# A change to a kernel

A Trainium2 kernel in raw Bass. Each change is traced through the code before it is run; then its result is given, and at the end why.

## The inputs

From the reference program:

~~~python
D_MODEL = 2048
BATCH = 1
SEQ = 256
DEPTH = 1
N_MIXERS = 2
HEAD_DIM = 128
GDN_QK_HEADS = D_MODEL // HEAD_DIM
GDN_V_HEADS = 2 * GDN_QK_HEADS
GDN_CONV = 4
GDN_CHUNK = 64
GDN_DQK = GDN_QK_HEADS * HEAD_DIM
GDN_DV = GDN_V_HEADS * HEAD_DIM
GDN_CONV_CH = 2 * GDN_DQK + GDN_DV
GDN_IN = GDN_CONV_CH + GDN_DV + 2 * GDN_V_HEADS
NSA_Q_HEADS = D_MODEL // HEAD_DIM
NSA_KV_HEADS = NSA_Q_HEADS // 4
NSA_GROUP = NSA_Q_HEADS // NSA_KV_HEADS
N_BRANCH = 3
CMP_LEN = 32
CMP_STRIDE = 16
SLC_LEN = 64
SLC_TOP = 16
WINDOW = 512
NSA_QBLOCK = 64
NSA_DQ = NSA_Q_HEADS * HEAD_DIM
NSA_DKV = NSA_KV_HEADS * HEAD_DIM
NSA_IN = NSA_DQ + 6 * NSA_DKV + NSA_Q_HEADS * N_BRANCH
_FF_RAW = -(-8 * D_MODEL // 3)
D_FF = -(-_FF_RAW // 256) * 256
ROPE_THETA = 10000.0
POS_OFFSET_MAX = 32768
LN_EPS = 1e-5
NORM_EPS = 1e-6
ALPHA_DN = (2 * DEPTH) ** 0.25
BETA_DN = (8 * DEPTH) ** -0.25
CHUNK = 64
CONV_WIDTH = D_MODEL
CONV_K = 3
SSM_WIDTH = D_MODEL // 2
SSM_GROUP = 16
SSM_STATE = 64
def setup_inputs(seed=0):
    out = dict(first_inputs(seed))
    for name, value in second_inputs(seed + 1).items():
        if name != "x":
            out[name + "_2"] = value
    return out
def setup_inputs(seed=0):
    import zlib
    import numpy as np
    out = dict(_drawn_inputs(seed))
    spreads = {}
    factors = {'mod_b': 4.884,
     'ln_b': 3.617,
     'gdn_norm_w': 3.353,
     'norm_g_2': 5.887,
     'a_re_2': 64.0,
     'a_im_2': 64.0,
     'log_dt_2': 64.0,
     'b_re_2': 64.0,
     'b_im_2': 64.0,
     'c_re_2': 64.0,
     'c_im_2': 64.0,
     'b_glu_2': 200.0,
     'final_g_2': 22.039,
     'd_skip_2': 4.817,
     'w_glu_2': 7.005,
     'w_out_b_2': 4.262}
    for name, (base, spread) in spreads.items():
        noise = np.random.default_rng([zlib.crc32(name.encode()), seed]).standard_normal(out[name].shape)
        drawn = base * np.exp(spread * noise) if base else spread * noise
        out[name] = __import__('jax').numpy.asarray(drawn.astype(out[name].dtype))
    for name, factor in factors.items():
        out[name] = (out[name] * factor).astype(out[name].dtype)
    return out
~~~

## The kernel

This version passes the check below. Parts that the changes do not touch are left out, as marked.

~~~python
import math
from contextlib import ExitStack
import concourse.bass as bass
import concourse.mybir as mybir
F32 = mybir.dt.float32
F32R = mybir.dt.float32r
ALU = mybir.AluOpType
ACT = mybir.ActivationFunctionType
P = 128
T = 256
TT = T // P
D = 2048
KD = D // P
NH = 32
# ... lines 15 to 19 left out
KF = FF // P
# ... lines 21 to 31 left out
def order(*names):
    return {n: i + 1 for i, n in enumerate(names)}
# ... lines 34 to 44 left out
RING = 3
PAUSE = (3, 4, 23)
PIECES = ((0, 2), (2, 4), (4, 8), (8, 12), (12, 16))
# ... lines 48 to 50 left out
CK_FF = 40
CK_FB = CK_FF + 16
CK_FD = CK_FB + 24 * (KF // 4 - 1)
CK_HYB = CK_FD + 8
# ... lines 55 to 58 left out
CK_LAST = CK_TAIL + 3 * 28
CK_O = CK_LAST + 20
CK_END = CK_O + 32
AHEAD = 3
# ... lines 63 to 99 left out
def loads_order():
    def beside(first, until, *at):
        return [x for t in range(first, until) for x in [("mod", t)] + [("chunk", n) for n, m in at if m == t]]
    return [
        [("chunk", 0)] + beside(9, 18, (1, 9), (2, 10), (3, 11), (4, 14), (5, 15)),
        [("chunk", 6)] + beside(18, 26, (7, 18), (8, 19), (9, 19), (10, 22), (11, 23)),
        [("chunk", 12)] + beside(26, 32, (13, 26), (14, 27), (15, 28), (16, 31), (17, 31)),
# ... lines 107 to 110 left out
def build(nc, A, out):
    ctx = ExitStack()
    with ctx:
# ... lines 114 to 122 left out
        msk = {s: masks[:, i, :] for i, s in enumerate(LEVELS)}
# ... lines 124 to 139 left out
        arena = sb("arena", [P, ARENA])
# ... lines 141 to 195 left out
        late = [arena[:, n:n + 1024].rearrange("p (k n) -> p k n", n=512)
# ... lines 197 to 208 left out
        def split(name, off, n):
            return [over(f"{name}{p}", arena_at + 4 * (off + i * n * T), n, T) for i, p in enumerate("hl")]
# ... lines 211 to 215 left out
        o_s = [over("oh", x_at, NH, T), over("ol", arena_at, NH, T)]
        h_s = [over("hh", h_at, KD, T), over("hl", x_at, KD, T)]
        res = arena[:, A1:B1].rearrange("p (t n) -> p t n", t=TT)
        at[0] = 0
        hg_s = split("hg", 0, 4)
# ... lines 221 to 250 left out
        wh = [over(f"wh{i}", wr_at + 4096 * (4 + i) if i < RING else arena_at + 4 * wx_at, 2, 512) for i in range(4)]
        wl = [over(f"wl{i}", wr_at + 4096 * (7 + i) if i < RING else arena_at + 4 * (wx_at + 1024), 2, 512)
# ... lines 253 to 292 left out
        m_s = [over("mh", arena_at + 4 * ya_at, KD, T), over("ml", arena_at + 4 * m_at, KD, T)]
# ... lines 294 to 316 left out
        def halves(bank):
            return bank[:].rearrange("p (t n) -> p t n", t=TT)
        pg = [ctx.enter_context(nc.psum_tensor(f"pg{i}", [P, 1024], F32)) for i in range(2)]
        pd = [ctx.enter_context(nc.psum_tensor(f"pd{i}", [P, 1024], F32)) for i in range(2)]
# ... lines 321 to 367 left out
        s_bd = sem("s_bd")
        s_be = sem("s_be")
        s_fin = sem("s_fin")
        s_half = sem("s_half")
        s_mid = sem("s_mid")
# ... lines 373 to 379 left out
        s_lc = sem("s_lc")
        s_ck = sem("s_ck")
# ... lines 382 to 451 left out
        def _(sp):
# ... lines 453 to 487 left out
            def load(j, per, c, src):
                if isinstance(j, int) and c < 4:
                    sp.wait_ge(s_low, N_GDN + c + 1)
                sp.wait_ge(s_lc, j * per + (c + 1))
# ... lines 492 to 505 left out
            loads(0, 0, CK_FF, w_gu, 0, 8)
            loads(0, 0, CK_FF + 8, w_gu, FF, 8)
# ... lines 508 to 511 left out
            loads(0, 0, CK_FD - 24, w_gu, FF - 512, 8)
            loads(0, 0, CK_FD - 16, w_gu, 2 * FF - 512, 8)
            for i, (late, n) in enumerate(LAST_DOWN):
                for t in range(2):
                    k = KF - 8 + 4 * late + 2 * t
                    load(0, 0, CK_FD - 8 + 2 * i + t, w_down[:, k:k + 2, n * 512:(n + 1) * 512])
# ... lines 518 to 520 left out
            with sp.Fori(0, 4) as j:
                for g, col in enumerate((C_V, C_CG, C_ZA, C_BG)):
# ... lines 523 to 533 left out
            for g in range(4):
                loads(0, 0, CK_O + 8 * g, w_o, 512 * g, 8)
            for i, (t, half) in enumerate(((0, 0), (0, 1), (1, 1))):
# ... lines 537 to 541 left out
        def _(pool):
# ... lines 543 to 548 left out
            def late_load(i):
                k = 2 * i
                pool.dma_start(late[i], mod_w[:, k:k + 2, LATE * 128 + 512:LATE * 128 + 1024]).then_inc(s_lw[i], 16)
            def low(g, c):
                pool.wait_ge(s_hi, g * NCH + (c + 1))
                nc.gpsimd.tensor_tensor(wl[c % RING][:], wraw[c % 4], wh[c % RING][:].bitcast(F32), ALU.subtract)\
                    .then_inc(s_low, 1)
# ... lines 556 to 563 left out
            for c, v in enumerate((EPS, LN_EPS, LN_QSCALE, 1.0)):
# ... lines 565 to 579 left out
            def batch(it, last=False):
# ... lines 581 to 584 left out
                for t in range(1, 22):
                    if t == 5:
                        pool.wait_ge(s_v, it * len(VO) + VO["lm"])
                    low(it + 1, t + 2)
                    if last:
# ... lines 590 to 597 left out
                if not last:
                    for t in range(RING):
                        low(it + 2, t)
# ... lines 601 to 605 left out
            for t in range(21, NCH):
                low(0, t)
            for t in range(RING):
                low(1, t)
# ... lines 610 to 620 left out
            with nc.allow_non_contiguous_dma("small parameters"):
# ... lines 622 to 624 left out
                for c, nm in ((1, "im"), (0, "re")):
                    for g in range(2):
                        for i in range(4):
                            pool.wait_ge(s_ck, 4 + 8 * (1 - c) + 4 * g + i)
# ... lines 629 to 635 left out
                for c, nm in enumerate(("re", "im")):
                    for g in range(2):
                        pool.wait_ge(s_ck, 20 + 2 * c + g)
# ... lines 639 to 657 left out
            pool.wait_ge(s_ck, CK_FF + 4)
# ... lines 659 to 709 left out
            pool.wait_ge(s_ck, CK_LAST + 8 + 4)
            row_load(fg_row, A["final_g_2"], s_be)
        @block.tensor
        def _(pe):
# ... lines 714 to 737 left out
            for t, n in enumerate(V_ROWS):
# ... lines 739 to 762 left out
            pe.sem_inc(s_ck, 4)
            def gchunk(g, c):
# ... lines 765 to 773 left out
                bank, first, last = pg[grp % 2], kp == 0, kp == 7
                if first_g and grp == 2:
                    bank = pd[1]
                if grp == 2:
                    for t in range(TT):
                        for k in range(2):
                            for i, (x, w) in enumerate(((0, wh), (0, wl), (1, wh))):
                                m = nc.tensor.matmul(halves(bank)[:, t, :], h_s[x][:, 2 * kp + k, t * P:(t + 1) * P],
                                                     w[c % RING][:, k, :], skip_group_check=True,
                                                     start=(first and k == 0 and i == 0),
                                                     stop=(last and k == 1 and i == 2))
                        if last and t == 0 and not first_g:
# ... lines 786 to 788 left out
                for n in range(4):
                    if c == 0 and not first_g and n % 2 == 0:
                        pe.wait_ge(s_zo, 2 * g - 1 + n // 2)
                    for k in range(2):
                        for i, (w, x) in enumerate(((wh, 0), (wh, 1), (wl, 0))):
                            m = nc.tensor.matmul(bank[:, n * T:(n + 1) * T], w[c % RING][:, k, n * P:(n + 1) * P],
                                                 h_s[x][:, 2 * kp + k, :], skip_group_check=True,
                                                 start=(first and k == 0 and i == 0 and n % 2 == 0),
                                                 stop=(last and k == 1 and i == 2))
                m.then_inc(s_pk, 1)
            def ochunk(c):
# ... lines 800 to 805 left out
                for h in range(TT):
                    if c == 0:
                        pe.wait_ge(s_zo, 2 * NIT - 1 + h)
                    for k in range(2):
                        for i, (x, w) in enumerate(((0, wh), (0, wl), (1, wh))):
                            m = nc.tensor.matmul(halves(pg[g])[:, h, :], o_s[x][:, 2 * kp + k, h * P:(h + 1) * P],
                                                 w[c % RING][:, k, :], skip_group_check=True,
                                                 start=(kp == 0 and k == 0 and i == 0), stop=False)
                m.then_inc(s_pk, 1)
            def gate_flip_rows():
                pe.wait_ge(s_v0, V0["beta"])
                pe.wait_ge(s_a0, A0["decay"])
                for t, (row, w) in enumerate(((3, 0), (3, 1), (2, 0), (2, 1), (1, 0), (1, 1))):
                    m = tr(pd[0][:, 512 + t * NH:512 + (t + 1) * NH], gx[0:NH, row, w * P:(w + 1) * P])
                m.then_inc(s_p0, 1)
            def gate_sums(c):
                for k in range(4 * c, 4 * c + 4):
                    for i, (a, x) in enumerate(((0, 0), (0, 1), (1, 0))):
                        m = nc.tensor.matmul(pd[0][0:2 * NH, 512:512 + T], wb[a][:, k * 64:(k + 1) * 64], h_s[x][:, k, :],
                                             start=(k == 0 and i == 0), stop=(k == KD - 1 and i == 2),
                                             skip_group_check=True)
# ... lines 827 to 1009 left out
                    mod_flip(1)
                yield
                V("on")
                for c in range(TT):
                    for h in range(VH):
                        m = tr(pdv(1)[:, c, h], oz[:, c * VH + h, :])
                m.then_inc(s_ot, 1)
                yield
            def beside(steps, before, project, pause=PAUSE):
                project(0)
                next(steps)
                if before:
                    next(before)
                for c in range(1, NCH):
                    project(c)
                    if c not in pause:
                        next(steps)
                return steps
            steps = beside(delta(0), None, lambda c: gchunk(1, c), FIRST_PAUSE)
            for j in range(1, NIT - 1):
                steps = beside(delta(j), steps, lambda c: gchunk(j + 1, c))
            steps = beside(delta(NIT - 1), steps, ochunk)
            def chunk(j, per, c, bank, act, k0, first, last):
                pe.wait_ge(s_lc, j * per + (c + 5))
                s = c % 4
                for n in range(4):
                    for k in range(2):
                        for i, (w, x) in enumerate(((wh, 0), (wh, 1), (wl, 0))):
                            m = nc.tensor.matmul(bank[:, n * T:(n + 1) * T], w[s][:, k, n * P:(n + 1) * P],
                                                 act[x][:, k0 + k, :], skip_group_check=True,
                                                 start=(first and k == 0 and i == 0 and n % 2 == 0),
                                                 stop=(last and k == 1 and i == 2))
                m.then_inc(s_ck, 1)
            def tchunk(j, per, c, bank, act, k0, first, last, halfway=None):
                pe.wait_ge(s_lc, j * per + (c + 5))
                s = c % 4
                for h in range(TT):
                    for k in range(2):
                        for i, (x, w) in enumerate(((0, wh), (0, wl), (1, wh))):
                            m = nc.tensor.matmul(halves(bank)[:, h, :], act[x][:, k0 + k, h * P:(h + 1) * P],
                                                 w[s][:, k, :], skip_group_check=True,
                                                 start=(first and k == 0 and i == 0),
                                                 stop=(last and k == 1 and i == 2))
# ... lines 1053 to 1058 stand in the diff
                        need(t)
                    tchunk(j, per, c + t, bank, act, 2 * t, t == 0, t == n - 1)
            def row_of(bank, col):
                for k in range(8):
                    m = nc.tensor.matmul(bank[:, k * P:(k + 1) * P], modt[:, col + k:col + k + 1].broadcast_to([P, P]),
                                         ident[:], start=(k % 4 == 0), stop=(k % 4 == 3), skip_group_check=True)
                return m
            def group(j, per, c, bank, act, n, need=None, k0=0):
                for t in range(n):
# ... lines 1068 to 1074 stand in the diff
                elif t == 8:
# ... lines 1076 to 1082 stand in the diff
                    pe.wait_ge(s_v, NIT * len(VO))
                    for i in range(2):
                        m = row_of(pd[i], 2 * KD + 8 * i)
                    m.then_inc(s_pp, 1)
                if t == 15:
                    pe.wait_ge(s_ap, 1)
                    pe.wait_ge(s_raw, 48)
                    pe.wait_ge(s_craw[1], 128)
                    pe.wait_ge(s_vx, 1)
                    for c in range(3):
                        m = tr(pd[0][:, c * PAIRS:(c + 1) * PAIRS], araw[0:PAIRS, c, :])
                    m.then_inc(s_pp, 1)
                    for c in range(8):
                        m = tr(pd[1][:, c * P:(c + 1) * P], craw[1][:, c, :])
                    m.then_inc(s_pp, 1)
                if t == 19:
                    pe.wait_ge(s_craw[0], 128)
                    pe.wait_ge(s_ap, 2)
                    for c in range(8):
                        m = tr(pd[0][:, c * P:(c + 1) * P], craw[0][:, c, :])
                    m.then_inc(s_pp, 1)
                if t == 22:
                    pe.wait_ge(s_acc, LATE + 8)
                    pe.wait_ge(s_ap, 4)
# ... lines 1107 to 1113 stand in the diff
                        for c in range(8):
                            m = tr(pd[i][:, c * P:(c + 1) * P],
                                   bbar[i][:, 4 * c:4 * c + 4, :].rearrange("p a b -> p (a b)"))
                    m.then_inc(s_pp, 1)
            def flip(n, p, src, bank):
                pe.wait_ge(s_xn, 5 * n + p + 1)
                for k in range(*PIECES[p]):
                    for h in range(TT):
                        m = tr(bank[:, k % 4 * T + h * P:k % 4 * T + (h + 1) * P], src[:, h, k * P:(k + 1) * P])
                m.then_inc(s_tr, 1)
            pe.wait_ge(s_ap, 7)
            pe.wait_ge(s_ev, 3)
            row_of(pg[0], 5 * KD).then_inc(s_pp, 1)
            row_of(pd[1], 5 * KD + 8).then_inc(s_pp, 1)
            flip(0, 0, res, pd[0])
            flip(0, 1, res, pd[0])
            pe.wait_ge(s_ap, 9)
            flip(0, 2, res, pd[1])
            def normed(n, t, src, bank):
                if t == 2:
                    flip(n, 3, src, bank)
                if t == 4:
                    pe.wait_ge(s_hx, 5 * n + 2)
                    flip(n, 4, src, pd[0])
                pe.wait_ge(s_hn, 8 * n + t + 1)
            def down(j, per, c, it):
                pe.wait_ge(s_hg, it + 1)
                for n in range(4):
                    pe.wait_ge(s_dn, it * 4 + (n + 1))
                    for t in range(2):
                        tchunk(j, per, c + 2 * n + t, pd[n % 2], hg_s, 2 * t, t == 0, t == 1)
            def last_downs(it):
                for i, (late, n) in enumerate(LAST_DOWN):
                    if n == 0:
# ... lines 1148 to 1156 stand in the diff
                pe.wait_ge(s_hm, it + 1)
                for k in range(4):
                    for h in range(TT):
                        m = tr(bank[:, k * T + h * P:k * T + (h + 1) * P], halves(fl(hgt))[:, h, k * P:(k + 1) * P])
                m.then_inc(s_ht, 1)
            def gate_chunk(j, t):
                if t == 3:
                    pe.wait_ge(s_dn, j * 4 + 1)
                    hidden_flip(j, pd[0])
            tgroup(0, 0, CK_FF, pg[0], h_s, 8, lambda t: normed(0, t, res, pg[1]))
            tgroup(0, 0, CK_FF + 8, pg[1], h_s, 8)
            def gate_and_up(j, per, c, it):
                pe.wait_ge(s_sg, it + 1)
                tgroup(j, per, c, pg[0], h_s, 8, lambda t: gate_chunk(it, t))
                pe.wait_ge(s_hm, it + 1)
                tgroup(j, per, c + 8, pg[1], h_s, 8)
            with pe.Fori(0, KF // 4 - 2) as j:
                gate_and_up(j, 24, CK_FB, j)
                down(j, 24, CK_FB + 16, j)
            gate_and_up(0, 0, CK_FD - 24, KF // 4 - 2)
            last_downs(KF // 4 - 2)
            flip(1, 0, xs, pd[0])
            flip(1, 1, xs, pd[0])
            flip(1, 2, xs, pg[1])
            def inverse_rows():
                pe.wait_ge(s_rs, 3 * TT)
                for t in range(TT):
                    m = nc.tensor.matmul(pd[0][:, t * P:(t + 1) * P], rs[:, TT + t:TT + t + 1].broadcast_to([P, P]),
                                         ident[:], start=True, stop=True)
                m.then_inc(s_rr, 1)
            def state_in(j, q):
                pe.wait_ge(s_cur, j * 2 + (q // 4 + 1))
                pe.wait_ge(s_h, j * 8 + (q + 2))
                for c in range(2):
                    for p in (q, q + 1):
                        r = slice(32 * (p % 4), 32 * (p % 4) + 32)
                        m = nc.tensor.matmul(pd[0][:, (p % 2) * 512 + c * T:(p % 2) * 512 + (c + 1) * T],
                                             bcur[q // 4][r, c, :], ucur[q // 4][r, :], start=True, stop=True)
                        if c == 1:
                            m.then_inc(s_xp, 1)
            def state_out(j, q):
                pe.wait_ge(s_h, j * 8 + (q + 4))
                if q % 4 == 0:
                    pe.wait_ge(s_yt, j * 2 + (q // 4 + 1))
# ... lines 1201 to 1211 left out
            group(0, 16, CK_HYB, pg[0], h_s, 8, lambda t: normed(1, t, xs, pd[1]))
            group(0, 16, CK_HYB + 8, pg[1], h_s, 8, lambda t: inverse_rows() if t == 5 else None)
            pe.wait_ge(s_ut, 1)
            group(1, 16, CK_HYB, pg[0], h_s, 8, lambda t: first_state() if t == 4 else None)
            pe.wait_ge(s_uz, 1)
            group(1, 16, CK_HYB + 8, pg[1], h_s, 8)
            def flip_tokens(src):
                for k in range(4):
                    for h in range(TT):
                        m = tr(pg[1][:, k * T + h * P:k * T + (h + 1) * P], halves(fl(src))[:, h, k * P:(k + 1) * P])
# ... lines 1222 to 1229 left out
            for j in range(4):
                for t in range(32):
# ... lines 1232 to 1243 left out
                    tchunk(j, 32, CK_MIX + t, pg[(t // 8) % 2], h_s, 2 * (t % 8), t % 8 == 0, t % 8 == 7)
                    unit = 4 * j + t // 8
                    if t % 8 == 1:
                        state_out(j, t // 4)
                        if unit < 15:
                            state_in((unit + 1) // 4, 2 * ((unit + 1) % 4))
                    if t == 1 and j > 0:
                        gate_flip(j - 1)
                    if t == 17:
                        value_flip(j)
            pe.wait_ge(s_za, 5)
            tgroup(0, 0, CK_GA, pg[0], h_s, 8, lambda t: gate_flip(3) if t == 2 else None)
            pe.wait_ge(s_ya, 5)
            pe.wait_ge(s_yl, 1)
            for i, bank in enumerate((pd[1], pg[1])):
                group(0, 0, CK_GLU + 4 * i, bank, yb_s, 4)
            def tail(j, per, c, n, last=False, first=False):
                pe.wait_ge(s_gb, n + 1)
                tgroup(j, per, c, pd[1], h_s, 8)
                pe.wait_ge(s_m, n + 1)
                tgroup(j, per, c + 8, pd[0], ya_s, 8, (lambda t: pe.wait_ge(s_yal, t // 2 + 1)) if first else None)
                pe.wait_ge(s_ms, n + 1)
                if first:
                    pe.wait_ge(s_glu, 2)
                    pe.wait_ge(s_yg, 2)
                tgroup(j, per, c + 16, pg[1], yg_s, 4)
                if not last:
                    pe.wait_ge(s_gate, n + 1)
                    tgroup(j, per, c + 20, pg[0], h_s, 8, lambda t: mixed_flip(n) if t == 2 else None)
            def mixed_flip(n):
                pe.wait_ge(s_mx, n + 1)
                for k in range(4):
                    for h in range(TT):
                        m = tr(pg[1][:, k * T + h * P:k * T + (h + 1) * P], halves(fl(mt))[:, h, k * P:(k + 1) * P])
                m.then_inc(s_mf, 1)
            pe.wait_ge(s_glu, 1)
            tail(0, 0, CK_TAIL, 0, first=True)
            with pe.Fori(1, 3) as j:
                tail(j, 28, CK_TAIL, j)
            tail(0, 0, CK_LAST, 3, last=True)
            pe.wait_ge(s_gb, 5)
            pe.wait_ge(s_m, 5)
            def mixed_need(t):
                if t == 2:
                    mixed_flip(3)
                pe.wait_ge(s_ms, t // 2 + 2)
# ... lines 1290 to 1300 stand in the diff
            a = nc.scalar.activation
            act.dma_start(cstage, A["c"][0].rearrange("(r c) -> r c", c=P)).then_inc(s_c, 16)
            with nc.allow_non_contiguous_dma("small vectors"):
                rows = []
                def vrow(col, src):
                    n = src.shape[0]
                    tile, r = col // P, col % P
                    assert r + n <= P
                    rows.append((vstage[r:r + n, tile, :], src))
                one = lambda a: a.rearrange("(r c) -> r c", c=P)
                vrow(V_MODB, one(A["mod_b"][0]))
                vrow(V_C, one(A["c"][0]))
                vrow(V_FG, one(A["final_g_2"]))
                vrow(V_LNG, A["ln_g"][0].rearrange("a (r c) -> (a r) c", c=P))
                vrow(V_LNB, A["ln_b"][0].rearrange("a (r c) -> (a r) c", c=P))
                vrow(V_NG, one(A["norm_g_2"][0]))
                vrow(V_CW2, A["conv_w_2"][0].rearrange("a (r c) -> (a r) c", c=P))
                cw = A["gdn_conv_w"][0].rearrange("a (r c) -> (a r) c", c=P)
                vrow(V_CW, cw[0:P, :])
                vrow(V_CW + P, cw[P:2 * P, :])
                vrow(V_NW, A["gdn_norm_w"])
                vrow(V_BGLU, one(A["b_glu_2"][0]))
                vrow(V_DSK, A["d_skip_2"][0].rearrange("(r a) c -> r (a c)", r=8))
                assert len(rows) == N_VEC
                for dst, src in rows:
                    act.dma_start(dst, src).then_inc(s_vec, 16)
            nc.scalar.preload_act_table_set("silu_and_others")
            act.wait_ge(s_p0, 1)
            a(condt[:], pd[1][:, 0:KD], ACT.Silu).then_inc(s_a0, 1)
            act.wait_ge(s_p0, 2)
            a(vc[:, 0:512], pd[0][:, 512:1024], ACT.Copy).then_inc(s_a0, 1)
            a(vc[:, 512:V_DSK + 8], pd[1][:, 512:V_DSK + 8], ACT.Copy).then_inc(s_a0, 1)
            def mod_row(s):
                act.wait_ge(s_md, 4 * (s + 1))
                a(acc[:, s % 2, :], pd[0][:, 0:512], ACT.Copy).then_inc(s_mr, 1)
            mod_row(0)
            for b in range(4):
                act.wait_ge(s_p0, 3 + b)
                a(xT[:, 4 * b:4 * b + 4, :].rearrange("p a b -> p (a b)"), (pg[0], pg[1], pd[1], pg[0])[b][:], ACT.Copy)\
                    .then_inc(s_a0, 1)
            act.wait_ge(s_wba, 48)
            for w in range(2):
                m = a(gate_cols(wb[0][:], w), gate_cols(wba, 1 - w), ACT.Copy)
            m.then_inc(s_wb1, 1)
            mod_row(1)
            def gh(g, c):
                act.wait_ge(s_w[c % 4], g * 128 + gdn_bytes(g, c))
                act.wait_ge(s_pk, g * NCH + (c + 1))
                a(wh[c % RING][:], wraw[c % 4], ACT.Copy).then_inc(s_hi, 1)
            def h_high(c):
                act.wait_ge(s_h1, c + 1)
                a(h_s[0][:, 4 * c:4 * c + 4, :].rearrange("p a b -> p (a b)"),
# ... lines 1353 to 1511 left out
            def beside(j, taps=True):
                steps = delta(j, taps)
                for t in range(1, 24):
                    if t < 5 and not taps:
                        o_high(t + 2)
                    if t < 22:
                        gh(j + 1, t + 2)
                    elif taps:
                        gh(j + 2, t - 22)
                    else:
                        act.wait_ge(s_pk, N_GDN + t - 21)
                        high(0, 0, t - 22)
                    if t == 8 and taps:
                        tap(j + 1, 0)
                    if t == 16 and taps:
                        tap(j + 1, 1)
                    if isinstance(j, int) and j == NIT - 2 and t in OUT_EARLY:
                        o_high(OUT_EARLY[t])
                    if t in STEP_AT:
                        next(steps)
                for _ in steps:
                    pass
# ... lines 1534 to 1537 left out
            def high(j, per, c):
                act.wait_ge(s_w[c % 4], j * (4 * per) + (W_GDN + 16 * (c // 4 + 1)))
                act.wait_ge(s_ck, j * per + (c + 1))
                a(wh[c % 4][:], wraw[c % 4], ACT.Copy).then_inc(s_hc, 1)
            def stream(j, per, c, n, events={}):
                for t in range(n):
                    if not (isinstance(j, int) and c + t + AHEAD >= CK_END):
                        high(j, per, c + t + AHEAD)
                    if t in events:
                        events[t]()
            def used(j, per, c):
                act.wait_ge(s_ck, j * per + (c + 5))
            def o_high(i):
                k = slice(4 * i, 4 * i + 4)
                a(fl(o_s[0][:, k, :]), fl(oT[:, k, :]), ACT.Copy).then_inc(s_oh, 1)
            with act.Fori(0, NIT - 2) as j:
                beside(j)
                turn(j)
            beside(NIT - 2)
            turn(NIT - 2)
            beside(NIT - 1, False)
# ... lines 1559 to 1583 left out
            stream(0, 0, 0, CK_FF, {3: ga1_out, 15: prep0, 19: prep1, 24: prep2, 38: prep3})
# ... lines 1585 to 1612 left out
            stream(0, 0, CK_FF, 16, {1: lambda: lift(0, 3, first_tmp, first_banks[3], g1, b1),
                                     3: lambda: lift(0, 4, first_tmp, first_banks[4], g1, b1),
                                     7: lambda: gates(0, 0, CK_FF + 7, 0)})
            with act.Fori(0, KF // 4 - 1) as j:
                stream(j, 24, CK_FB, 24, {7: lambda: gates(j, 24, CK_FB + 7, j + 1)})
            stream(0, 0, CK_FD, 8)
# ... lines 1619 to 1643 left out
            def again_high(c):
                act.wait_ge(s_hu, c + 1)
                used(1, 16, CK_HYB + 9 + 2 * c)
                a(fl(h_s[0][:, 4 * c:4 * c + 4, :]), fl(hq[c]), ACT.Copy).then_inc(s_hv, 1)
            stream(0, 16, CK_HYB, 16, {1: lambda: lift(1, 3, hq, second_banks[3], g2n, b2n),
# ... lines 1649 to 1651 left out
            stream(1, 16, CK_HYB, 16, {**{10 + 2 * c: (lambda c=c: again_high(c)) for c in range(3)},
# ... lines 1653 to 1666 left out
            with act.Fori(0, 4) as j:
                stream(j, 32, CK_MIX, 32, {7: lambda: out_v(j), 18: lambda: last_tap(j), 23: lambda: out_za(j)})
# ... lines 1669 to 1690 left out
            stream(0, 0, CK_GA, 8, {0: gelu, 7: lambda: out_ga(0, 0, CK_GA + 7)})
            stream(0, 0, CK_GLU, 8, {3: lambda: out_glu(0), 7: lambda: out_glu(1)})
            stream(0, 0, CK_TAIL, 28, {**{t: (lambda t=t: ya_high(t)) for t in range(4)},
                                       7: lambda: out_gb(0, 0, CK_TAIL + 7, 0),
                                       27: lambda: (act.wait_ge(s_m, 2), out_ga(0, 0, CK_TAIL + 27))})
            with act.Fori(1, 3) as j:
                stream(j, 28, CK_TAIL, 28, {7: lambda: out_gb(j, 28, CK_TAIL + 7, j),
                                            27: lambda: out_ga(j, 28, CK_TAIL + 27)})
            stream(0, 0, CK_LAST, 20, {7: lambda: out_gb(0, 0, CK_LAST + 7, 3)})
# ... lines 1700 to 1714 left out
            stream(0, 0, CK_O, 32, {8 * g + 12: (lambda g=g: squares_o(g)) for g in range(3)})
# ... lines 1716 to 1723 left out
        def _(dve):
# ... lines 1725 to 1742 left out
            def hidden_low(c):
                dve.wait_ge(s_h2, c + 1)
                x4, h4, l4 = (b[:, 4 * c:4 * c + 4, :].rearrange("p a b -> p (a b)") for b in (xT, h_s[0], h_s[1]))
                v.tensor_tensor(l4, x4, h4.bitcast(F32), ALU.subtract).then_inc(s_h3, 1)
            def first_low(n):
                dve.wait_ge(s_hi, n + 1)
                v.tensor_tensor(wl[n % RING][:], wraw[n % 4], wh[n % RING][:].bitcast(F32), ALU.subtract)\
# ... lines 1750 to 1766 left out
            def late_half(i):
                dve.wait_ge(s_lw[i], 16)
                for k in range(2):
                    kk = 2 * i + k
                    if kk == 0:
                        m = v.tensor_scalar(late_acc, late[i][:, k, :], condt[:, kk:kk + 1], None, ALU.mult)
                    else:
                        m = stt(out=late_acc, in0=late[i][:, k, :], scalar=condt[:, kk:kk + 1], in1=late_acc,
# ... lines 1775 to 1856 left out
            def delta(it, mods):
# ... lines 1858 to 1862 left out
                for i, name in enumerate(("rnq", "rn")):
# ... lines 1864 to 1938 left out
                else:
                    low(0, 0, 0)
# ... lines 1941 to 1943 left out
                else:
                    low(0, 0, 1)
# ... lines 1946 to 1962 left out
            def o_low(i):
                dve.wait_ge(s_oh, i + 1)
                k = slice(4 * i, 4 * i + 4)
                v.tensor_tensor(fl(o_s[1][:, k, :]), fl(oT[:, k, :]), fl(o_s[0][:, k, :]).bitcast(F32),
# ... lines 1967 to 1991 left out
            def low(j, per, c):
                dve.wait_ge(s_hc, j * per + (c + 1))
                v.tensor_tensor(wl[c % 4][:], wraw[c % 4], wh[c % 4][:].bitcast(F32), ALU.subtract).then_inc(s_lc, 1)
            def stream(j, per, c, n, events={}):
                for t in range(n):
                    if not (isinstance(j, int) and c + t + AHEAD >= CK_END):
                        low(j, per, c + t + AHEAD)
                    if t in events:
                        events[t]()
            def used(j, per, c):
                dve.wait_ge(s_ck, j * per + (c + 5))
            dve.sem_inc(s_lc, 4)
# ... lines 2004 to 2016 left out
            low(0, 0, 2)
# ... lines 2018 to 2031 left out
            def scaled(g, bank, row):
                link(v.tensor_tensor(halves(bank), halves(bank), wide(row, g), ALU.mult))
# ... lines 2034 to 2039 left out
            def normalise(dst, p):
                k0, k1 = PIECES[p]
                cut = slice(P * k0, P * k1)
# ... lines 2043 to 2049 left out
            def split_up(n, p, tmp, k0, k1):
                dve.wait_ge(s_hx, 5 * n + p + 1)
                c = k0 // 4
                parts(h_s, slice(k0, k1), tmp[c % len(tmp)][:, k0 - 4 * c:k1 - 4 * c, :]).then_inc(s_hn, (k1 - k0) // 2)
# ... lines 2054 to 2102 left out
                yield mul(tD, tA, aim)
                yield link(tt(tC, tC, tD, ALU.subtract))
                yield mul(r, tC, den)
                wide = lambda x: x.unsqueeze(2).broadcast_to([P, PAIRS, 32])
                yield mul(bbar[0], braw[0], wide(xr))
                yield mul(bbar[1], braw[1], wide(r))
                yield link(tt(bbar[0], bbar[0], bbar[1], ALU.subtract))
                yield mul(bbar[1], braw[1], wide(xr))
                yield mul(braw[0], braw[0], wide(r))
                tt(bbar[1], bbar[1], braw[0], ALU.add).then_inc(s_vp, 1)
            def advance(gen, n):
                for _ in range(n):
                    next(gen, None)
            angle_steps, input_steps = angles(), inputs()
            def beside(t):
                if t == 3:
                    factors()
                if t in LATE_AT:
                    late_half(LATE_AT[t])
                if t == 24:
                    dve.wait_ge(s_late, 1)
                    link(v.tensor_reduce(modt[:, 92:96], pd[0][:, 512:1024].rearrange("p (q t) -> p q t", t=P),
                                         mybir.AxisListType.X, ALU.add))
                    link(v.tensor_tensor(modt[:, 92:96], modt[:, 92:96], vc[:, V_MODB + 92:V_MODB + 96], ALU.add))
                if t == 13:
                    log_steps()
                elif 16 <= t < 24:
                    advance(angle_steps, 7)
                elif t == 24:
                    advance(angle_steps, 1000)
                elif 25 <= t < 37:
                    advance(input_steps, 4)
                elif t == 37:
                    advance(input_steps, 1000)
                g, _, last = out_chunk(t)
                if last:
                    used(0, 0, t)
                    if g == 0:
                        dve.wait_ge(s_ap, 1)
                        dve.wait_ge(s_res, 16)
                    scaled(g, pg[g % 2], ga1_row)
                    part = res[:, :, 512 * g:512 * (g + 1)]
                    stt(out=part, in0=part, scalar=ALPHA, in1=halves(pg[g % 2]), op0=ALU.mult, op1=ALU.add)\
# ... lines 2146 to 2152 stand in the diff
                else:
                    used(0, 0, CK_FF - 1)
                bank, part = halves(pg[1])[:, t, :], res[:, t, 1536:2048]
                link(v.tensor_tensor(bank, bank, ga1_row[:, 1536:2048], ALU.mult))
# ... lines 2157 to 2162 stand in the diff
            first_tmp = (sg, hgt)
            split_up(0, 0, first_tmp, 0, 2)
            split_up(0, 1, first_tmp, 2, 4)
            normalise(res, 3)
            low(0, 0, CK_FF - 1 + AHEAD)
            split_up(0, 2, first_tmp, 4, 6)
            def first_rest():
                split_up(0, 2, first_tmp, 6, 8)
                normalise(res, 4)
            def carry(c):
                if c == 0:
                    dve.wait_ge(s_tr, 5)
                    dve.wait_ge(s_bc, 32)
                part = res[:, :, 512 * c:512 * (c + 1)]
                link(stt(out=part, in0=part, scalar=ALPHA, in1=wide(g_row, c), op0=ALU.mult, op1=ALU.mult))
                link(stt(out=part, in0=wide(b_row, c), scalar=ALPHA, in1=part, op0=ALU.mult, op1=ALU.add))
            def hidden(j, per, c, it):
                restart()
                used(j, per, c)
                dve.wait_ge(s_sg, it + 1)
                v.tensor_tensor(fl(hgt), fl(sg), pg[1][:], ALU.mult).then_inc(s_hm, 1)
            def hidden_parts(it, bank=pd[0], dst=hg_s):
                restart()
                dve.wait_ge(s_ht, it + 1)
                link(v.tensor_copy(fl(dst[0][:, 0:4, :]), bank[:]))
                v.tensor_tensor(fl(dst[1][:, 0:4, :]), bank[:], fl(dst[0][:, 0:4, :]).bitcast(F32), ALU.subtract)\
                    .then_inc(s_hg, 1)
            def down(j, per, c, n):
                used(j, per, c)
                scaled(n, pd[n % 2], ga2_row)
                part = res[:, :, 512 * n:512 * (n + 1)]
                v.tensor_tensor(part, part, halves(pd[n % 2]), ALU.add).then_inc(s_dn, 1)
            stream(0, 0, CK_FF, 16, {0: first_rest, 1: lambda: split_up(0, 3, first_tmp, 8, 12),
                                     3: lambda: split_up(0, 4, first_tmp, 12, 16),
                                     **{5 + 3 * c: (lambda c=c: carry(c)) for c in range(4)},
                                     15: lambda: hidden(0, 0, CK_FF + 15, 0)})
            dve.sem_inc(s_dn, 2)
            dve.wait_ge(s_ap, 9)
            def ffn_events(j, per, c, it):
                return {3: lambda: hidden_parts(it), 15: lambda: hidden(j, per, c + 15, it + 1),
                        **{17 + 2 * n: (lambda n=n: down(j, per, c + 17 + 2 * n, n)) for n in range(4)}}
            with dve.Fori(0, KF // 4 - 2) as j:
                stream(j, 24, CK_FB, 24, ffn_events(j, 24, CK_FB, j))
            def down_last(n):
                down(0, 0, (CK_FD - 3, CK_FD - 1, CK_FD + 3)[n], n)
                dve.wait_ge(s_dn, 2 + KF - 8 + n + 1)
                stats(n)
            stream(0, 0, CK_FD - 24, 24, {3: lambda: hidden_parts(KF // 4 - 2),
                                          15: lambda: hidden(0, 0, CK_FD - 9, KF // 4 - 1),
                                          18: lambda: hidden_parts(KF // 4 - 1, pg[0], h_s),
                                          21: lambda: down_last(0), 23: lambda: down_last(1)})
            stream(0, 0, CK_FD, 7, {3: lambda: down_last(2)})
            restart()
            for t in range(TT):
                if t == 0:
                    dve.wait_ge(s_mid, 2)
                else:
                    used(0, 0, CK_FD + 7)
                bank, part = halves(pd[1])[:, t, :], res[:, t, 1536:2048]
# ... lines 2222 to 2232 left out
            low(0, 0, CK_FD + 7 + AHEAD)
# ... lines 2234 to 2261 left out
            def again_low(c):
# ... lines 2263 to 2265 left out
                v.tensor_tensor(fl(h_s[1][:, k, :]), fl(hq[c]), fl(h_s[0][:, k, :]).bitcast(F32), ALU.subtract)\
# ... lines 2267 to 2312 left out
            for j in range(2):
                stream(j, 16, CK_HYB, 16, {t: (lambda n=16 * j + t: hybrid(n)) for t in range(16)})
# ... lines 2315 to 2363 left out
            for j in range(4):
                restart()
                stream(j, 32, CK_MIX, 32, {
# ... lines 2367 to 2395 left out
            def mixed_parts(n):
# ... lines 2397 to 2399 left out
                link(v.tensor_copy(fl(m_s[0][:, k, :]), pg[1][:]))
                v.tensor_tensor(fl(m_s[1][:, k, :]), pg[1][:], fl(m_s[0][:, k, :]).bitcast(F32), ALU.subtract)\
                    .then_inc(s_ms, 1)
            stream(0, 0, CK_GA, 8, {3: lambda: out_ya(3), 4: gelu_parts})
            stream(0, 0, CK_GLU, 8, {4: lambda: gated(0), 7: lambda: gated(1)})
            def tail(j, per, c, n, count, more={}):
                stream(j, per, c, count, {15: lambda: out_a(j, per, c + 15, n), 19: lambda: out_b(j, per, c + 19, n),
# ... lines 2407 to 2411 left out
            def out_o(g):
                used(0, 0, CK_O + 8 * g + 7)
                part = res[:, :, 512 * g:512 * (g + 1)]
                v.tensor_tensor(part, part, halves(pd[g % 2]), ALU.add).then_inc(s_x3, 1)
# ... lines 2416 to 2420 left out
            stream(0, 0, CK_O, 32, {2: lambda: mixed_parts(3), **{8 * g + 7: (lambda g=g: out_o(g)) for g in range(3)},
                                    **{8 * g + 14: (lambda g=g: weigh(g)) for g in range(3)}})
            for t in range(TT):
                if t == 0:
                    dve.wait_ge(s_half, 1)
                else:
                    used(0, 0, CK_O + 31)
                v.tensor_tensor(res[:, t, 1536:2048], res[:, t, 1536:2048], halves(pd[1])[:, t, :], ALU.add).then_inc(s_x3, 1)
# ... lines 2429 to 2456 left out
~~~

## The check

Each version is built for the chip and then run in the instruction-level simulator with its race detector on. The run must end, and the outputs must be finite and agree with the reference within bounds. A version can fail by a data race, a semaphore race, a deadlock, NaN or inf, wrong values, a read of memory that it has not written, or a refusal by the build. The simulator fills memory that was never written with NaN and refuses most reads of bytes that still belong to an earlier tile.

## Change 1, to the kernel above

~~~diff
--- before.py
+++ after.py
@@ -1053,6 +1053,21 @@
                     if h == 0 and halfway:
                         m.then_inc(halfway, 1)
                 m.then_inc(s_ck, 1)
+            def two_last(c, bank, act, k0, halfway):
+                for h in range(TT):
+                    for t in range(2):
+                        if h == 0:
+                            pe.wait_ge(s_lc, c + t + 5)
+                        s = (c + t) % 4
+                        for k in range(2):
+                            for i, (x, w) in enumerate(((0, wh), (0, wl), (1, wh))):
+                                m = nc.tensor.matmul(halves(bank)[:, h, :], act[x][:, k0 + 2 * t + k, h * P:(h + 1) * P],
+                                                     w[s][:, k, :], skip_group_check=True, start=False,
+                                                     stop=(t == 1 and k == 1 and i == 2))
+                        if h == 0 and t == 1:
+                            m.then_inc(halfway, 1)
+                        if h == 1:
+                            m.then_inc(s_ck, 1)
             def tgroup(j, per, c, bank, act, n, need=None):
                 for t in range(n):
                     if need:
@@ -1068,7 +1083,7 @@
                     if need:
                         need(t)
                     chunk(j, per, c + t, bank, act, k0 + 2 * t, t == 0, t == n - 1)
-            for t in range(CK_FF):
+            for t in range(CK_FF - 1):
                 g, k, last = out_chunk(t)
                 if t < 8:
                     pe.wait_ge(s_os, k // 2 + 1)
@@ -1076,7 +1091,10 @@
                     pe.wait_ge(s_ev, 1)
                 elif t == 24:
                     pe.wait_ge(s_ev, 2)
-                tchunk(0, 0, t, pg[g % 2], o_s, 2 * k, g >= 2 and k == 0, last, s_mid if t == CK_FF - 1 else None)
+                if t < CK_FF - 2:
+                    tchunk(0, 0, t, pg[g % 2], o_s, 2 * k, g >= 2 and k == 0, last)
+                else:
+                    two_last(t, pg[g % 2], o_s, 2 * k, s_mid)
                 if t == 0:
                     next(steps)
                 if t == 2:
@@ -1107,7 +1125,7 @@
                     for q in range(4):
                         m = tr(pd[0][:, 512 + q * P:512 + (q + 1) * P], late_acc[:, q * P:(q + 1) * P])
                     m.then_inc(s_late, 1)
-                if t == 38:
+                if t == 37:
                     pe.wait_ge(s_vp, 1)
                     pe.wait_ge(s_ap, 4)
                     for i in range(2):
@@ -1148,9 +1166,12 @@
                         pe.wait_ge(s_hg, it + late + 1)
                     if not late:
                         pe.wait_ge(s_dn, it * 4 + (n + 1))
-                    for t in range(2):
-                        tchunk(0, 0, CK_FD - 8 + 2 * i + t, pd[n % 2], (hg_s, h_s)[late], 2 * t, late == 0 and t == 0,
-                               late == 1 and t == 1, s_mid if i == 7 and t == 1 else None)
+                    if i == 7:
+                        two_last(CK_FD + 6, pd[1], h_s, 0, s_mid)
+                    else:
+                        for t in range(2):
+                            tchunk(0, 0, CK_FD - 8 + 2 * i + t, pd[n % 2], (hg_s, h_s)[late], 2 * t,
+                                   late == 0 and t == 0, late == 1 and t == 1)
                     if i == 0:
                         hidden_flip(it + 1, pg[0])
             def hidden_flip(it, bank):
@@ -1290,11 +1311,11 @@
             for g in range(4):
                 if g >= 2:
                     pe.wait_ge(s_x3, g - 1)
-                for t in range(8):
+                for t in range(6 if g == 3 else 8):
                     if g == 0:
                         mixed_need(t)
-                    tchunk(0, 0, CK_O + 8 * g + t, pd[g % 2], m_s, 2 * t, t == 0, t == 7,
-                           s_half if g == 3 and t == 7 else None)
+                    tchunk(0, 0, CK_O + 8 * g + t, pd[g % 2], m_s, 2 * t, t == 0, t == 7)
+            two_last(CK_O + 30, pd[1], m_s, 12, s_half)
         @block.scalar
         def _(act):
             link, restart = chain(act, s_aa)
@@ -2146,7 +2167,7 @@
                         .then_inc(s_ev, 1)
                     dve.wait_ge(s_ev, g + 1)
                     stats(g)
-            stream(0, 0, 0, CK_FF - 1, {t: (lambda t=t: beside(t)) for t in range(CK_FF - 1)})
+            stream(0, 0, 0, CK_FF - 2, {t: (lambda t=t: beside(t)) for t in range(CK_FF - 2)})
             for t in range(TT):
                 if t == 0:
                     dve.wait_ge(s_mid, 1)
@@ -2157,6 +2178,7 @@
                 stt(out=part, in0=part, scalar=ALPHA, in1=bank, op0=ALU.mult, op1=ALU.add).then_inc(s_ev, 1)
                 dve.wait_ge(s_ev, 4 + t)
                 stats_last(t)
+            low(0, 0, CK_FF - 2 + AHEAD)
             dve.wait_ge(s_rs, TT)
             for p in range(3):
                 normalise(res, p)
~~~

### Trace

1. The hunks in order:
   - A new tensor-queue helper `two_last` touches one PSUM tensor, `wh`/`wl` slots `(c+t)%4`, and semaphores `s_lc`, `s_ck` and `halfway`.
   - The first projection loop ends at t=38 instead of 39. Its last trip calls `two_last` on `pg[1]` with `s_mid`.
   - The bbar transposes into `pd[0]`/`pd[1]` move from t=38 to t=37.
   - `last_downs` entry 7 becomes `two_last(CK_FD + 6, pd[1], h_s, 0, s_mid)`.
   - The output projection runs 6 chunks for g=3, then `two_last(CK_O + 30, pd[1], m_s, 12, s_half)`.
   - The vector stream covers 38 trips instead of 39, and `low(0,0,41)` is issued after the two half evacuations.

2. Semaphore scale. `dve.sem_inc(s_lc, 4)` plus one per `low` puts `s_lc` at c+5 after low(c). `pe.sem_inc(s_ck, 4)` plus one per chunk puts `s_ck` at c+5 after chunk c. `high(c)` waits for `s_ck >= c+1`, which means chunk c-4 is finished. `load(c)` waits for `s_lc >= c+1`, which means low(c-4) is finished.

3. Does `two_last` compute the two chunks it replaces? For c=38 the order is: h=0,t=0 waits for 43 and uses slot 2; h=0,t=1 waits for 44 and uses slot 3; then h=1,t=0 and h=1,t=1. The waits stand only under `h == 0`, but both come before h=1 on the same queue, so h=1 is covered. The rows are `k0 + 2*t + k`. `CK_FF` is 40, and `s_ev` is waited on at t=8 and t=24, which agrees with 16 chunks for g=3. So k is 14 at t=38, k0 is 28, and rows 28 to 31 of 32 are read. The old code's `2 * k` at t=39 fits 30 and 31. `out_chunk` itself is left out.

4. Accumulation flags. `two_last` uses `start=False` throughout. A `[P, 1024]` fp32 tensor holds two 2 KiB banks, and `halves(bank)[:, h, :]` is one bank each. Each half is opened earlier by its own start: t=24 for g=3 through `g >= 2 and k == 0`, the late=0 entry for the down projection, and t==0 of the g=3 output loop. Nothing between restarts those banks, because the t=37 transposes go to `pd` while g=3 accumulates in `pg[1]`. The sums add in another order only across halves, not within one.

5. Can a weight slot be refilled too early? Chunk c's slot is now read in h=0 and again in h=1 after chunk c+1's first half. The `s_ck` increment for c sits on the last matmul of h=1,t=0, which is the slot's last reader. `high(42)` waits for `s_ck >= 43`, reached exactly there, and writes slot 2. Chunk 39 is still reading slot 3, and `high(43)` waits for 44, after h=1,t=1. The Trainium skill's TensorE page states that matmuls start and end in program order, so one increment on the last covers the earlier ones. Each final matmul carries a single increment: `halfway` for h=0, `s_ck` for h=1.

6. Does the early release of half 0 race with the matrix writes? `s_mid` is put on h=0,t=1's last matmul, so bank 0 is complete. The vector engine then scales bank 0 while the tensor engine writes bank 1. The PSUM page makes collisions per bank and quadrant, and these are different banks. Half 1 waits for `used(0, 0, CK_FF - 1)`, `s_ck >= 44`, the last increment. That is ordered as well.

7. Deadlock at the first site: chunk 39 is needed before chunk 38 is counted. The tensor queue wants low(39). The vector stream of 38 trips issues lows 3 to 40, the last at t=37. low(40) needs high(40), which needs chunk 36. So lows 38, 39 and 40 never depend on chunk 38. Only after the stream does the vector queue wait for `s_mid`. The cycle does not form.

8. Dropped trip t=38 held low(41) and `beside(38)`. In `beside`, the arms cover t up to 37, `advance(input_steps, 1000)` is at 37, and `last` is false for 38. `LATE_AT` is left out, but the t=22 transposes wait for `s_acc >= LATE + 8` and t=24 reads the late result, so a late half at 38 would be too late for the passing code.

9. low(41) moved behind the halves. It waits for `s_hc >= 42`, from high(41) in the scalar trip t=38, which needs chunk 37. The first consumer is chunk 41, waiting for `s_lc >= 46`. For its weights chunk 40 needs only low(40), already issued. load(45) waits for 46 too, and `high(45)` comes in the scalar stream starting at `CK_FF`. Between low(40) and low(41) the vector queue waits on `s_mid`, `s_ck` 44 and its own `s_ev`; the first two come from `two_last`, which needs nothing beyond low(39). The low order stays 40, 41, 42, so the counts of `s_lc` keep their meaning. Part of `stats_last` is left out.

10. Event at t=37. The tensor queue waits there for `s_vp >= 1`. The vector queue reaches it by `beside(37)` at the latest, behind at most low(40), which needs chunk 36, already issued before. On the tensor queue chunk 37 precedes the event, so low(40) and the input steps can finish without the event. `s_ap >= 4` was wanted at t=22 as well, so it is met. Are `pd` banks free? `late_acc`'s reduction from `pd[0]` is in `beside(24)`, ahead of `s_vp` on the same vector queue, and that queue's wait covers it. The reader of the new contents is `prep3`, at scalar trip 38, after high(41). high(41) needs only chunk 37, so `prep3` cannot be stuck before the event. Next is high(42), which needs chunk 38, and nothing in `two_last` needs the scalar engine past high(39). The later `pe.wait_ge(s_ap, 7)` still guards reuse of `pd`.

11. Second site. `down_last` uses chunks CK_FD-3, CK_FD-1 and CK_FD+3 for n=0,1,2, which are i=2, 3 and 5 of `LAST_DOWN`; the last evacuation is of `pd[1]` into 1536:2048, so i=7 is late=1, n=3. The old call used rows 0 and 2 of `h_s` with chunks CK_FD+6 and +7, as the new call does. The vector stream of 7 trips issues lows to CK_FD+9, whose high needs chunk CK_FD+5, the end of i=6. It thus finishes before the `s_mid >= 2` wait without needing chunk CK_FD+6. `s_mid` receives exactly two increments, from one queue.

12. Third site. For g=3, t=0 to 5 covers rows 0 to 11 of `m_s`; `two_last` takes 12 to 15 with chunks CK_O+30 and +31. The `g >= 2` wait on `s_x3` still precedes them. low(CK_O+31) comes at trip 28 and needs chunk 27; the `CK_END` guard stops later ones. Events at trips 28 to 31 include `weigh(2)`, whose body is left out; should it wait on chunk 30, the tensor queue still moves, since its lows are issued. The final count of `s_ck` is CK_O+36, which `used(0, 0, CK_O + 31)` asks for.

13. Weighing. No fault was followed to an end. The riskiest new access is the second read of slot 2 in h=1 while refills are pending; it is closed by `if h == 1: m.then_inc(s_ck, 1)`. What remains uncertain is the hidden parts of `stats_last`, `prep3` and the input steps. The forecast is a pass.

Verdict before the run: it passes the check (chance of passing: 90 in 100).

### Result

The version passed the check. It also gave the right result on a Trainium2 chip.

## Why change 1 passed

A near version failed with a data race:

~~~text
RaceCondition: Single-core race (core 0)
WRITE(arena) without proper synchronization with prior op READ(arena) which is PE instruction #7256, but this WRITE is only synchronized with PE instructions through #7247. The current op is SDMA packets on SWDGE queue 0 (qPoolDynamic) engines 0,1,2,3,4,5,6,7,8,9,10,11,12,13,14,15 (#97 on engine 0).
Prior Instruction I-10576 :  PE Matmult out=[dt.float32@pd1_set:[[1024, 128], [1, 128]]] in=[dt.float32@ident_set:[[128, 128], [1, 128]], dt.float32@arena_set+25600:[[31900, 128], [1, 128]]] start_tensor_calc=True stop_tensor_calc=True is_transpose=True tile_size=(128, 128) tile_position=(0, 0) 
[cut]
~~~

From that version to this one:

~~~diff
--- before.py
+++ after.py
@@ -1126,5 +1126,5 @@
                         m = tr(pd[0][:, 512 + q * P:512 + (q + 1) * P], late_acc[:, q * P:(q + 1) * P])
                     m.then_inc(s_late, 1)
-                if t == 38:
+                if t == 37:
                     pe.wait_ge(s_vp, 1)
                     pe.wait_ge(s_ap, 4)
~~~

The fragile place is the release of the bbar bytes in the arena. The flip reads `bbar[i][:, 4 * c:4 * c + 4, :]` and sends no `s_ck` increment of its own. The pool queue stands at `pool.wait_ge(s_ck, CK_FF + 4)`, that is 44, which chunk 39 reaches (39 + 5). In the old loop the flip at t=38 preceded chunk 39, so 44 covered it. `two_last` now issues chunks 38 and 39 inside trip 38. A flip left at `t == 38` comes after that call in the same trip and lies behind both increments.

`if t == 37:` puts the flip before `two_last`, so its `s_ck` increments come after the transposes. The TensorE page states that matmuls complete in program order, and a transpose is a matmul.

The near version kept `t == 38`. Its message says that the pool DMA was ordered with PE only through #7247, while the reader is #7256, a transpose into `pd1`. This fits the code: #7247 would be the last matmul of `two_last`, then eight transposes into `pd[0]`, then the first into `pd[1]`. The DMA's own line is left out; that it follows this wait is likely. The near version's harm on a chip was not run.

The trace in hindsight. The forecast was right, but the trace never tested the risk that decides the case. Step 10 asked about deadlock and "Are `pd` banks free?", and not who later overwrites the arena bytes that the flip reads; the printed `pool.wait_ge(s_ck, CK_FF + 4)` appears nowhere. Step 13 accordingly named another riskiest access, the second read of slot 2. Steps 2 to 7 and 11 soundly close the slot reuse, bank split and cycles. Steps 3, 4 and 8 lean on `out_chunk` or `LATE_AT`, step 9 on `stats_last`, step 10 on `prep3`, step 11 on `LAST_DOWN`, step 12 on `weigh`, all left out; the pass settles those doubts for the simulator, and the right chip result agrees.

To carry over. When chunks are merged so that their counting increments come earlier than a neighbouring read on the same queue, find every wait on that count on other queues and check that the read still precedes the increment that meets it, including reads that have no release of their own.
